# A change to a kernel

A Trainium2 kernel in raw Bass. Each change is traced through the code before it is run; then its result is given, and at the end why.

## The inputs

From the reference program:

~~~python
D_MODEL = 1024
BATCH = 1
SEQ = 1024
DEPTH = 1
DEC_BATCH = 8
DEC_SEQ = 8
PAST_LEN = 8192
PAGE_SIZE = 128
D_MIX = D_MODEL
RG_WIDTH = D_MIX // 2
RG_HEADS = 8
RG_HEAD_DIM = RG_WIDTH // RG_HEADS
CONV_WIDTH = 4
RG_C = 8.0
GLA_WIDTH = D_MIX - RG_WIDTH
GLA_HEADS = 4
GLA_DV = GLA_WIDTH // GLA_HEADS
GLA_DK = GLA_DV // 2
GLA_KEY_WIDTH = GLA_HEADS * GLA_DK
GLA_GATE_RANK = 16
GLA_GATE_NORMALIZER = 16.0
GLA_CHUNK = 32
D_FF = 2816
N_MEM = 256
XA_HEADS = 4
XA_HEAD_DIM = D_MODEL // XA_HEADS
EPS = 1e-6
OFF_RG_X = 0
OFF_RG_Y = OFF_RG_X + RG_WIDTH
OFF_Q = OFF_RG_Y + RG_WIDTH
OFF_K = OFF_Q + GLA_KEY_WIDTH
OFF_V = OFF_K + GLA_KEY_WIDTH
OFF_G = OFF_V + GLA_WIDTH
OFF_A = OFF_G + GLA_WIDTH
D_IN = OFF_A + GLA_GATE_RANK
kernel_name = "hymba_rglru_gla_macaron_memxattn_step"
~~~

The reference program's inputs, by name, type and shape:

~~~text
x_prompt: float32 [1, 1024, 1024]
x_sample: float32 [8, 8, 1024]
cache_mem_k: float32 [8, 256, 4, 256]
cache_mem_v: float32 [8, 256, 4, 256]
state_conv: float32 [8, 3, 512]
state_rglru: float32 [8, 512]
state_gla: float32 [8, 4, 64, 128]
mem_prompt: float32 [1, 256, 1024]
ffn1_norm: float32 [1024]
ffn1_w_gate: float32 [1024, 2816]
ffn1_w_up: float32 [1024, 2816]
ffn1_w_down: float32 [2816, 1024]
mix_norm: float32 [1024]
w_in: float32 [1024, 2576]
conv_w: float32 [4, 512]
conv_b: float32 [512]
rg_w_a: float32 [8, 64, 64]
rg_b_a: float32 [8, 64]
rg_w_x: float32 [8, 64, 64]
rg_b_x: float32 [8, 64]
rg_lambda: float32 [512]
rg_out_norm: float32 [512]
gla_w_a2: float32 [16, 256]
gla_b_a2: float32 [256]
gla_out_norm: float32 [128]
w_out: float32 [1024, 1024]
xattn_norm: float32 [1024]
mem_norm: float32 [1024]
w_cq: float32 [1024, 1024]
w_ck: float32 [1024, 1024]
w_cv: float32 [1024, 1024]
w_co: float32 [1024, 1024]
ffn2_norm: float32 [1024]
ffn2_w_gate: float32 [1024, 2816]
ffn2_w_up: float32 [1024, 2816]
ffn2_w_down: float32 [2816, 1024]
final_norm: float32 [1024]
~~~

## The kernel

This version passes the check below. Parts that the changes do not touch are left out, as marked.

~~~python
from contextlib import ExitStack
import concourse.bass as bass
from concourse import mybir
P = 128
D = 1024
KT = D // P
FF = 2816
FT = FF // P
SEQ, NSEQ, TS = 1024, 8, 8
SAMPLE = NSEQ * TS
TOK = SEQ + SAMPLE
MEM = 256
HEADS = 4
RANK = 16
CH = 32
# ... lines 16 to 18 left out
NMAX = 384
NPROMPT = [384, 384, 256]
TT = NMAX // P
# ... lines 22 to 29 left out
V_BA, V_BX, V_LAM, V_BA2 = 73, 77, 81, 85
NV = 87
C_ONES, C_ID, C_ROW, C_M32, C_M8, C_SCAN, C_SCAN2 = 0, 128, 256, 264, 392, 456, 840
NC_A = 256
NCONST = 1160
# ... lines 35 to 50 left out
        self.kind, self.n, self.groups, self.rows, self.N, self.outs = kind, n, groups, rows, N, outs
# ... lines 52 to 66 left out
    before = list(NORMS.values())
# ... lines 68 to 77 left out
TURN = {}
# ... lines 79 to 162 left out
def program(nc, a, out):
# ... lines 164 to 166 left out
    with ctx:
        def at(name, shape, offset, dtype=F32):
            offset = (offset + 31) // 32 * 32
            size = 4
            for s in shape[1:]:
                size *= s
            assert offset + size <= end, (name, offset + size - end)
            return nc.alloc_sbuf_tensor_at(name, shape, dtype, offset=offset), offset + size
# ... lines 175 to 179 left out
        vec, o = at("vec", [P, NV + 1], o)
        rgc, o = at("rgc", [P, 8, 4], o)
# ... lines 182 to 188 left out
        yb, _ = at("yb", [P, KT, TOK], operands)
# ... lines 190 to 194 left out
        frow, _ = at("frow", [P, 4, TOK], o)
# ... lines 196 to 204 left out
        S, _ = at("S", [P, 8, 2, P], hole_hi)
        qm, q = at("qm", [P, 2, KT, SAMPLE], hole_hi)
        pt0, _ = at("pt0", [P, 2 * HEADS, P], q)
        cmix, q = at("cmix", [P, NCONST - NC_A], hole_lo)
        pt1, _ = at("pt1", [P, 2 * HEADS, P], q)
# ... lines 210 to 214 left out
        pr, _ = at("pr", [P, 2, HEADS, MEM], hole_raw)
# ... lines 216 to 218 left out
        xn_lo, o2 = at("xn_lo", [P, KT, NMAX], o, F32R)
        o = o2
        mo_hi, o2 = at("mo_hi", [P, KT, NMAX], o, F32R)
        B, q = at("B", [P, 2, NMAX], o)
        s0_b, _ = at("s0_b", [P, 2, 2, P], q)
        I, _ = at("I", [P, 4, NMAX], o + 4 * 4 * NMAX)
        o = o2
        mo_lo, o2 = at("mo_lo", [P, KT, NMAX], o, F32R)
        s0_a, _ = at("s0_a", [P, NSEQ - 2, 2, P], o)
        Z, q = at("Z", [P, 2, NMAX], o)
        E_, _ = at("E_", [P, 2, NMAX], q)
        T_, _ = at("T_", [P, 4, NMAX], o + 4 * 4 * NMAX)
        osb, _ = at("osb", [P, 4, NMAX], o + 4 * 4 * NMAX)
        qa, _ = at("qa", [P, KT, NMAX], o)
        o = o2
        region = o
        xbuf, o = at("xbuf", [P, 4, 3 + NMAX], o)
        xs, o = at("xs", [P, 4, NSEQ, 3 + TS], o)
        ybuf, o = at("ybuf", [P, 4, NMAX], o)
        kmem, o2 = at("kmem", [P, KT, MEM], region)
        memx, _ = at("memx", [P, KT, MEM], o2)
        vmem, o2 = at("vmem", [P, 2, D], o2)
        o = max(o, o2)
        union = o
        gg, o = at("gg", [P, 4, NMAX], o)
        vt, o = at("vt", [P, TT, 4 * P], o)
# ... lines 245 to 247 left out
        hcar, o = at("hcar", [P, 4, 1], o)
        h0, o = at("h0", [P, 4, NSEQ], o)
        h0a, o = at("h0a", [P, 4, NSEQ], o)
        hlast, o = at("hlast", [P, 4, 1 + NSEQ], o)
        temps = o
# ... lines 253 to 261 stand in the diff
        mx, o = at("mx", [P, 2, 4, HEADS], o)
        ps = ctx.enter_context(nc.psum_tensor("ps", [P, 8, 512], F32))
        ones, ident = cst[:, C_ONES:C_ONES + P], cst[:, C_ID:C_ID + P]
        def mixc(c0, n):
            return cmix[:, c0 - NC_A:c0 - NC_A + n]
        def sem(name):
# ... lines 268 to 281 left out
        lam_done, wal_done = sem("lam_done"), sem("wal_done")
# ... lines 283 to 286 left out
        kdm_done, max_done, pr_done, ohi_done, qm_done, ss_done, sv_done = [
            sem(k) for k in ("kdm_done", "max_done", "pr_done", "ohi_done", "qm_done", "ss_done", "sv_done")]
# ... lines 289 to 291 left out
        def bank(*key):
            return ps[:, TURN[key][0], :]
        def fill_wait(eng, *key):
            b, used, _ = TURN[key]
            if used:
                eng.wait_ge(bank_free[b], used)
        def full_wait(eng, *key):
            b, _, filled = TURN[key]
# ... lines 300 to 304 left out
        def read_wait(eng, *key):
            b, used, _ = TURN[key]
            eng.wait_ge(bank_free[b], used + 1)
        def tokens(n):
            return slice(OFFS[n], OFFS[n] + NS[n])
        def s0(b):
            return s0_a[:, b] if b < NSEQ - 2 else s0_b[:, b - NSEQ + 2]
        def norm_source(kind, n, q):
# ... lines 313 to 317 left out
            return (memx if kind == "mem" else x)[:, 4 * q:4 * q + 4, slice(0, N) if kind == "mem" else tokens(n)]
        GATE_UP_STEPS = 6 * ITS
        DOWNS = 3 * KT * ITS
        def wait_source(eng, kind, n):
# ... lines 322 to 327 left out
            elif kind == "glo":
                for t in range(TT):
                    for e in range(2):
                        read_wait(eng, "o", n, t, e)
# ... lines 332 to 342 left out
        def _(sp):
# ... lines 344 to 346 left out
            sp.dma_start(cst[:, :], a["consts"][:, 0:NC_A]).then_inc(const_in, 16)
            sp.dma_start(vec[:, 0:NV], a["vectors"]).then_inc(const_in, 16)
# ... lines 349 to 376 left out
            for t in range(MIX_TILES):
                if t == 4:
                    sp.wait_ge(down_done, DOWNS)
                    sp.dma_start(cmix[:, :], a["consts"][:, NC_A:NCONST]).then_inc(mix_in, 16)
# ... lines 381 to 386 left out
                if t == FIRST["memk", 0] + 3:
# ... lines 388 to 390 left out
                    for j in range(4):
                        sp.dma_start(out["conv_s"][:, j, :, :], xs[:, j, :, TS:TS + 3]).then_inc(stored, 16)
# ... lines 393 to 402 left out
                if t == FIRST["memk", 0] + 7:
                    for b in range(NSEQ):
                        read_wait(sp, "kvs", b)
                    read_wait(sp, "kv", 2, 1, 3)
                    sp.dma_start(out["s_s"][:, 0:NSEQ - 2], s0_a[:, :, :, :]).then_inc(states_stored, 16)
                    sp.dma_start(out["s_s"][:, NSEQ - 2:NSEQ], s0_b[:, :, :, :]).then_inc(states_stored, 16)
                    sp.dma_start(out["s_p"], S[:, (SEQ // CH) % 8, :, :]).then_inc(states_stored, 16)
# ... lines 410 to 419 left out
            for n in range(3):
                p = NORMS["fin", n]
                for h in range(2):
                    if h == 0:
                        sp.wait_ge(normed, p.out0 + 1)
                    else:
                        read_wait(sp, "rb", "fin", n, 0)
# ... lines 427 to 430 left out
        def _(pool):
# ... lines 432 to 445 left out
        def _(act):
            chain = [0]
            def link(ins):
                chain[0] += 1
                ins.then_inc(act_chain, 1)
                act.wait_ge(act_chain, chain[0])
            def prep(slot_, uses):
                act.wait_ge(raw_in[slot_], 16 * uses)
                nc.scalar.activation(w_hi_sb[:, slot_, :], raw[:, slot_, :], ACT.Copy).then_inc(w_hi, 1)
# ... lines 455 to 474 left out
            def norm_root(kind, n):
                p = NORMS[kind, n]
                read_wait(act, "st", kind, n)
# ... lines 478 to 482 left out
            def ffn(f):
                kinds = (("ffn1", "mix"), ("ffn2", "fin"))[f]
                def step(q0, s, first):
                    _, n = ffn_step(first, s)
# ... lines 487 to 531 left out
                        if f == 0:
                            for t in range(3):
                                mix_prep(t)
                        norm(kinds[1], 0)
                body(0, True, False)
                with act.Fori(1, ITS - 1) as it:
# ... lines 538 to 555 stand in the diff
                    if j == 4:
                        act.wait_ge(wal_done, 2)
                    for i in range(4):
                        full_wait(act, "gate", n, 4 * (j - 4) + i)
                        dst, bias = ((R, V_BA), (I, V_BX))[j - 4]
                        ins = nc.scalar.activation(dst[:, i, 0:N], bank("gate", n, 4 * (j - 4) + i)[:, 0:N], ACT.Sigmoid,
                                                   bias=vec[:, bias + i:bias + i + 1])
                        release(ins, "gate", n, 4 * (j - 4) + i)
                if j == 6:
                    act.wait_ge(lam_done, 4)
                    for i in range(8):
                        read_wait(act, "gate", n, i)
                    for i in range(4):
                        nc.scalar.activation(T_[:, i, 0:N], R[:, i, 0:N], ACT.Tanh, scale=rgc[:, 5, i:i + 1])
                if j == 7:
                    for i in range(4):
                        ins = nc.scalar.activation(R[:, i, 0:N], R[:, i, 0:N], ACT.Exp, scale=rgc[:, 6, i:i + 1])
# ... lines 573 to 578 left out
            def gla_act(n):
                N = NS[n]
                read_wait(act, "z", n, 0)
                read_wait(act, "z", n, 1)
                link(nc.scalar.activation(E_[:, :, 0:N], Z[:, :, 0:N], ACT.Abs))
                link(nc.scalar.activation(E_[:, :, 0:N], E_[:, :, 0:N], ACT.Exp, scale=-1.0))
                nc.scalar.activation(E_[:, :, 0:N], E_[:, :, 0:N], ACT.Ln, bias=1.0).then_inc(soft_done, 1)
            def gla_exp(n):
                N = NS[n]
                act.wait_ge(b_out, n + 1)
                nc.scalar.activation(E_[:, :, 0:N], B[:, :, 0:N], ACT.Exp, scale=-1.0 / 16).then_inc(eneg_done, 1)
                act.wait_ge(db_out, n + 1)
                nc.scalar.activation(Z[:, :, 0:N], Z[:, :, 0:N], ACT.Exp, scale=1.0 / 16)
                nc.scalar.activation(B[:, :, 0:N], B[:, :, 0:N], ACT.Exp, scale=1.0 / 16).then_inc(edb_done, 1)
            def gla_gate(n):
                N = NS[n]
                act.wait_ge(evicted, FIRST["gla", n] + 12)
                nc.scalar.activation(gg[:, :, 0:N], gg[:, :, 0:N], ACT.Silu).then_inc(silug_done, 1)
# ... lines 597 to 603 stand in the diff
                for e in range(2):
                    full_wait(act, "o", n, t, e)
                    ins = nc.scalar.activation(osb[:, e:4:2, t * P:t * P + w],
                                               bank("o", n, t, e)[:, 0:2 * P].rearrange("p (a i) -> p a i", a=2)[:, :, 0:w], ACT.Copy)
                    release(ins, "o", n, t, e)
            for n in range(3):
# ... lines 610 to 675 left out
            def softmax(n, t):
# ... lines 677 to 679 left out
                if i >= 2:
                    full_wait(act, "pt", (i - 2) // TT, (i - 2) % TT, 1)
# ... lines 682 to 693 left out
            def out_hi(n, t):
                w = P if NPROMPT[n] > t * P else SAMPLE
                if w == P:
                    for q in range(2):
                        full_wait(act, "pv", n, t, q)
                        nc.scalar.activation(mo_hi[:, 4 * q:4 * q + 4, t * P:t * P + P],
                                             bank("pv", n, t, q)[:, :].rearrange("p (a i) -> p a i", a=4), ACT.Copy).then_inc(ohi_done, 1)
# ... lines 701 to 735 left out
        def _(dve):
            chain = [0]
            def link(ins):
                chain[0] += 1
                ins.then_inc(dve_chain, 1)
                dve.wait_ge(dve_chain, chain[0])
# ... lines 742 to 750 left out
            def norm_diag(kind, n, g):
# ... lines 752 to 755 left out
                nc.vector.tensor_tensor(diag[:, d % 2, 0:p.T, :], ident.rearrange("p (a i) -> p a i", a=1).to_broadcast([P, p.T, P]),
                                        st[:, 2, g * p.T:(g + 1) * p.T].rearrange("p (a i) -> p a i", i=1).to_broadcast([P, p.T, P]),
                                        ALU.mult).then_inc(diag_done, 1)
            def norm_sum(kind, n, q):
# ... lines 760 to 762 left out
                nc.vector.tensor_tensor(sq[:, 0, 0:p.N], sq[:, 0, 0:p.N], sq[:, 1, 0:p.N], ALU.add).then_inc(summed, 1)
# ... lines 764 to 770 left out
            def norm_rows(kind, n, between=None):
# ... lines 772 to 775 left out
                for half in range(p.groups * p.rows // 4):
                    for r in range(4):
# ... lines 778 to 788 left out
                        if row % p.rows == p.rows - 1:
                            release(ins, "rb", kind, n, g)
                            read_wait(dve, "rb", kind, n, g)
# ... lines 792 to 803 left out
                    rows = slice(4 * half, 4 * half + 4)
# ... lines 805 to 837 left out
            def ffn(f):
                G, X, Q = f * GATE_UP_STEPS, f * DOWNS, 3 * KT
                kinds = (("ffn1", "mix"), ("ffn2", "fin"))[f]
                def body(it, first, last=False):
                    q0 = 6 * it
                    for s in range(6):
# ... lines 844 to 860 left out
                        nc.vector.tensor_tensor(hf[:, s % 2, 0:N], sil[:, s % 2, 0:N], ps[:, b + 1, 0:N], ALU.mult).then_inc(h_done, 1)
# ... lines 862 to 868 left out
                    for n in range(3):
                        def add(m):
# ... lines 871 to 874 left out
                            nc.vector.scalar_tensor_tensor(out=x[:, m, tokens(n)], in0=ps[:, m % 4, 0:NS[n]], scalar=0.5,
                                                           in1=x[:, m, tokens(n)], op0=ALU.mult, op1=ALU.add).then_inc(x_added, 1)
                        if last and n == 1:
                            norm_sum(kinds[1], 0, 0)
                        if last and n == 2:
                            norm_head(kinds[1], 0, (1,))
                            for m in range(4):
                                add(m)
                            if f:
                                norm_sum("fin", 1, 0)
                            norm_wait_free(kinds[1], 0)
                            norm_rows(kinds[1], 0, lambda: [add(m) for m in range(4, KT)])
                        else:
                            for m in range(KT):
                                add(m)
                body(0, True)
# ... lines 891 to 910 stand in the diff
                N = NS[n]
                dve.wait_ge(tile_done, t + 1)
                src = ps[:, t % RING, 0:N]
                if kind == "rg":
                    if j < 4:
                        np_ = NPROMPT[n]
                        if n == 2:
                            nc.vector.tensor_copy(xs[:, j, :, 3:3 + TS], ps[:, t % RING, np_:N].rearrange("p (b t) -> p b t", t=TS))
# ... lines 919 to 928 left out
                else:
                    ins = nc.vector.tensor_tensor(x[:, j, tokens(n)], x[:, j, tokens(n)], src, ALU.add)
                ins.then_inc(evicted, 1)
            def evict_values(n):
                t = FIRST["gla", n]
                dve.wait_ge(tile_done, t + 4)
                for i in range(TT):
                    w = min(P, NS[n] - i * P)
                    if w < P:
                        nc.vector.memset(vt[w:P, i, :], 0.0)
                    ins = nc.vector.tensor_copy(vt[0:w, i, :], ps[0:w, i, :])
                ins.then_inc(evicted, 4)
            def rg_conv(n):
# ... lines 942 to 945 left out
                for tap in range(4):
                    for j in range(4):
                        w = vec[:, V_CW + 4 * tap + j:V_CW + 4 * tap + j + 1]
                        parts = [(xc[:, j, 0:np_], xbuf[:, j, tap:tap + np_])]
                        if n == 2:
                            parts.append((xc[:, j, np_:N].rearrange("p (b t) -> p b t", t=TS), xs[:, j, :, tap:tap + TS]))
                        for dst, src in parts:
                            if tap == 0:
                                ins = nc.vector.tensor_scalar(dst, src, w, vec[:, V_CB + j:V_CB + j + 1], ALU.mult, ALU.add)
                            else:
                                ins = nc.vector.scalar_tensor_tensor(out=dst, in0=src, scalar=w, in1=dst, op0=ALU.mult, op1=ALU.add)
                    if tap < 3:
                        link(ins)
                ins.then_inc(conv_done, 1)
                if n < 2:
                    dve.wait_ge(conv_done, n + 1)
                    link(nc.vector.tensor_copy(xbuf[:, :, 0:3], xbuf[:, :, np_:np_ + 3]))
            def rg_vec(n, j):
                N, np_ = NS[n], NPROMPT[n]
                if j == 7:
                    dve.wait_ge(decay_done, n + 1)
                    link(nc.vector.tensor_tensor(I[:, :, 0:N], I[:, :, 0:N], xc[:, :, 0:N], ALU.mult))
                    link(nc.vector.tensor_tensor(xc[:, :, 0:N], R[:, :, 0:N], R[:, :, 0:N], ALU.mult))
                    nc.vector.scalar_tensor_tensor(out=T_[:, :, 0:N], in0=xc[:, :, 0:N], scalar=1.0, in1=T_[:, :, 0:N],
                                                   op0=ALU.add, op1=ALU.mult).then_inc(mult_ready, 1)
                if j == 9:
                    dve.wait_ge(root_mult, n + 1)
                    link(nc.vector.tensor_tensor(I[:, :, 0:N], I[:, :, 0:N], T_[:, :, 0:N], ALU.mult))
                    if n == 2:
                        starts_a = R[:, :, np_:N].rearrange("p j (b t) -> p j b t", t=TS)[:, :, :, 0]
                        starts_u = I[:, :, np_:N].rearrange("p j (b t) -> p j b t", t=TS)[:, :, :, 0]
                        link(nc.vector.tensor_tensor(h0a[:, :, :], starts_a, h0[:, :, :], ALU.mult))
                        link(nc.vector.tensor_tensor(starts_u, starts_u, h0a[:, :, :], ALU.add))
                        link(nc.vector.memset(starts_a, 0.0))
# ... lines 980 to 985 left out
                    else:
                        nc.vector.tensor_copy(hlast[:, :, 0:1], xc[:, :, np_ - 1:np_])
                        nc.vector.tensor_copy(hlast[:, :, 1:], xc[:, :, np_ + TS - 1:N:TS])
                if j == 10:
                    dve.wait_ge(y_done, n + 1)
                    nc.vector.tensor_tensor(I[:, :, 0:N], xc[:, :, 0:N], ybuf[:, :, 0:N], ALU.mult).then_inc(rg_out, 1)
            def low_rank(n):
                N = NS[n]
                full_wait(dve, "low", n)
                ins = nc.vector.tensor_copy(al[:, 0:N], bank("low", n)[0:RANK, 0:N])
                release(ins, "low", n)
            def z_vec(n):
                N = NS[n]
                for j in range(2):
                    full_wait(dve, "z", n, j)
                    ins = nc.vector.tensor_scalar(Z[:, j, 0:N], bank("z", n, j)[:, 0:N], vec[:, V_BA2 + j:V_BA2 + j + 1], None, ALU.add)
# ... lines 1002 to 1004 left out
            def gla_cumsum(n):
                N, np_ = NS[n], NPROMPT[n]
                dve.wait_ge(soft_done, n + 1)
                link(nc.vector.scalar_tensor_tensor(out=Z[:, :, 0:N], in0=Z[:, :, 0:N], scalar=0.0, in1=E_[:, :, 0:N],
                                                    op0=ALU.min, op1=ALU.subtract))
                mask = mixc(C_SCAN2, N) if n == 2 else mixc(C_SCAN, N)
                for j in range(2):
                    ins = nc.vector.tensor_tensor_scan(B[:, j, 0:N], mask, Z[:, j, 0:N], 0.0, ALU.mult, ALU.add)
                ins.then_inc(b_out, 1)
                dve.wait_ge(b_out, n + 1)
                for lo, hi, c in [(0, np_, CH)] + ([(np_, N, TS)] if n == 2 else []):
# ... lines 1016 to 1020 left out
            def gla_scaled(n):
# ... lines 1022 to 1025 left out
                link(nc.vector.tensor_tensor(kd[:, :, 0:N], qk[:, 2:4, 0:N], Z[:, :, 0:N], ALU.mult))
                nc.vector.tensor_tensor(qk[:, 2:4, 0:N], qk[:, 2:4, 0:N], E_[:, :, 0:N], ALU.mult)
                nc.vector.scalar_tensor_tensor(out=qk[:, 0:2, 0:N], in0=qk[:, 0:2, 0:N], scalar=0.125, in1=B[:, :, 0:N],
                                               op0=ALU.mult, op1=ALU.mult).then_inc(qk_out, 1)
            def gla_scores(n, t):
                i = TT * n + t
                prompt = NPROMPT[n] > t * P
                w = P if prompt else SAMPLE
                mask = (mixc(C_M32, P) if prompt else mixc(C_M8, SAMPLE))[0:w, :].rearrange("p (a i) -> p a i", a=1).to_broadcast([w, 2, w])
                for e in range(2):
                    full_wait(dve, "at", n, t, e)
                    if i >= 2:
                        full_wait(dve, "o", (i - 2) // TT, (i - 2) % TT, e)
                    if w < P:
                        nc.vector.memset(AT[w:P, i % 2, 2 * e:2 * e + 2, 0:w], 0.0)
                    ins = nc.vector.tensor_tensor(AT[0:w, i % 2, 2 * e:2 * e + 2, 0:w],
                                                  bank("at", n, t, e)[0:w, 0:2 * w].rearrange("p (a i) -> p a i", a=2), mask, ALU.mult)
                    release(ins, "at", n, t, e)
            def gla_states(n, t, lo=0, hi=P // CH):
                tile = TT * n + t
                for c in range(lo, hi):
                    g = 4 * tile + c
                    full_wait(dve, "kv", n, t, c)
                    if g + 1 >= 8:
                        old = (g + 1 - 8) // 4
                        full_wait(dve, "o", old // TT, old % TT, 1)
                    for p in range(2):
                        for e in range(2):
                            rows = slice(64 * e, 64 * e + 64)
                            col = t * P + (c + 1) * CH - 1
                            ins = nc.vector.scalar_tensor_tensor(
                                out=S[rows, (g + 1) % 8, p, :], in0=S[rows, g % 8, p, :], scalar=B[rows, p, col:col + 1],
# ... lines 1058 to 1068 stand in the diff
                    for p in range(2):
                        for e in range(2):
                            rows = slice(64 * e, 64 * e + 64)
                            col = NPROMPT[2] + TS * b + TS - 1
                            ins = nc.vector.scalar_tensor_tensor(
                                out=s0(b)[rows, p, :], in0=s0(b)[rows, p, :], scalar=B[rows, p, col:col + 1],
                                in1=bank("kvs", b)[rows, (2 * p + e) * P:(2 * p + e + 1) * P], op0=ALU.mult, op1=ALU.add)
                    release(ins, "kvs", b)
            def gla_tile(n, t):
                gla_scores(n, t)
                if NPROMPT[n] > t * P:
                    gla_states(n, t)
# ... lines 1081 to 1092 stand in the diff
                z_vec(n)
                for j in range(4, 12):
                    evict("gla", n, j)
                    if n < 2 and j in (5, 10):
                        norm_sum("mix", n + 1, j // 10)
                    if j == 6:
# ... lines 1099 to 1122 left out
                    norm_rows("glo", n)
                    evict("rg", n + 1, 6)
                    evict("rg", n + 1, 7)
                    rg_conv(n + 1)
                else:
                    norm_sum("mem", 0, 0)
# ... lines 1129 to 1135 stand in the diff
                    evict("memk", 0, 0)
                    evict("memk", 0, 1)
                    gla_sample_states(0, 4)
                    evict("memk", 0, 2)
                    gla_sample_states(4, NSEQ)
                    evict("memk", 0, 3)
# ... lines 1142 to 1159 left out
            def row_max(n, t):
                w = P if NPROMPT[n] > t * P else SAMPLE
                i = TT * n + t
                for q in range(2):
                    full_wait(dve, "sc", n, t, q)
                    ins = nc.vector.tensor_reduce(mx[0:w, i % 2, 0, 2 * q:2 * q + 2],
                                                  bank("sc", n, t, q)[0:w, :].rearrange("p (a m) -> p a m", a=2), AX.X, ALU.max)
                link(ins)
                nc.vector.tensor_scalar(mx[0:w, i % 2, 1, :], mx[0:w, i % 2, 0, :], -1.0 / 16, None, ALU.mult).then_inc(max_done, 1)
            def normalise(n, t):
                w = P if NPROMPT[n] > t * P else SAMPLE
                i = TT * n + t
                for q in range(2):
                    read_wait(dve, "sc", n, t, q)
                link(nc.vector.reciprocal(mx[0:w, i % 2, 3, :], mx[0:w, i % 2, 2, :]))
                for h in range(HEADS):
                    ins = nc.vector.tensor_scalar(pr[0:w, i % 2, h, :], pr[0:w, i % 2, h, :], mx[0:w, i % 2, 3, h:h + 1], None, ALU.mult)
                ins.then_inc(pr_done, 1)
            def out_lo(n, t):
                w = P if NPROMPT[n] > t * P else SAMPLE
                m = 4 if w == P else 8
                for q in range(2 if w == P else 1):
                    key = ("pv", n, t, q) if w == P else ("ot", 2)
                    dve.wait_ge(ohi_done, 2 * (TT * n + t) + q + 1)
                    ins = nc.vector.tensor_tensor(mo_lo[:, 4 * q:4 * q + m, t * P:t * P + w],
                                                  bank(*key)[:, 0:m * w].rearrange("p (a i) -> p a i", a=m),
                                                  mo_hi[:, 4 * q:4 * q + m, t * P:t * P + w].bitcast(F32), ALU.subtract)
                    release(ins, *key)
            def sample_probs():
                for q in range(2):
                    read_wait(dve, "pt", 2, 2, q)
                link(nc.vector.memset(qm[:, :, :, :], 0.0))
                for b in range(NSEQ):
                    if b >= 2:
                        dve.wait_ge(sv_done, b - 1)
                        link(nc.vector.memset(qm[:, b % 2, :, TS * (b - 2):TS * (b - 1)], 0.0))
                    c = slice(TS * b, TS * b + TS)
                    nc.vector.tensor_copy(qm[:, b % 2, :, c], pt[(3 * TT - 1) % 2][:, :, c]).then_inc(qm_done, 1)
            def sample_queries(lo, hi):
                if lo == 0:
                    dve.wait_ge(evicted, FIRST["cq", 2] + 8)
                    link(nc.vector.memset(qm[:, :, :, :], 0.0))
                for b in range(lo, hi):
                    if b >= 2:
                        dve.wait_ge(ss_done, b - 1)
                        link(nc.vector.memset(qm[:, b % 2, :, TS * (b - 2):TS * (b - 1)], 0.0))
                    c = NPROMPT[2] + TS * b
                    nc.vector.tensor_copy(qm[:, b % 2, :, TS * b:TS * b + TS], qa[:, :, c:c + TS]).then_inc(qm_done, 1)
# ... lines 1208 to 1245 left out
        def _(pe):
# ... lines 1247 to 1282 left out
            def ffn(f):
# ... lines 1284 to 1335 left out
            def tile(t, k4, hi, lo, N, norm_of=None):
# ... lines 1337 to 1339 left out
                for k in range(KT):
                    if norm_of and k in (0, 4):
                        pe.wait_ge(normed, NORMS[norm_of].out0 + k // 4 + 1)
                    c = slice(k * P, k * P + P)
# ... lines 1344 to 1354 left out
            def token_tiles(first, hi, lo, N):
                pe.wait_ge(evicted, first)
                for k4 in range(4):
                    pe.wait_ge(w_lo, FFN_TILES + first + k4 + 1)
                    for kk in range(2):
                        k = 2 * k4 + kk
                        c = slice(kk * 512, kk * 512 + 512)
                        for i in range((N + P - 1) // P):
                            r = slice(i * P, min(N, i * P + P))
# ... lines 1364 to 1368 left out
            def gates(n):
                N = NS[n]
                pe.wait_ge(conv_done, n + 1)
                for j in range(8):
                    fill_wait(pe, "gate", n, j)
                    filled(nc.tensor.matmul(bank("gate", n, j)[:, 0:N], bd[:, j, :], xc[:, j % 4, 0:N], start=True, stop=True), "gate", n, j)
            def low_rank(n):
# ... lines 1376 to 1379 left out
                for k in range(KT):
                    ins = split_mm(bank("low", n)[0:RANK, 0:N], w_al_hi[:, k, :], w_al_lo[:, k, :], xn_hi[:, k, 0:N], xn_lo[:, k, 0:N],
                                   k == 0, k == KT - 1)
                filled(ins, "low", n)
            def decay_logits(n):
                N = NS[n]
                read_wait(pe, "low", n)
                for j in range(2):
                    fill_wait(pe, "z", n, j)
                    filled(nc.tensor.matmul(bank("z", n, j)[:, 0:N], w_a2[:, j * P:j * P + P], al[:, 0:N], start=True, stop=True), "z", n, j)
            def gla_a(n, t):
                prompt = NPROMPT[n] > t * P
                w = P if prompt else SAMPLE
                cols = slice(t * P, t * P + w)
                if t == 0:
                    pe.wait_ge(qk_out, n + 1)
                fill_wait(pe, "kdt", n, t)
                for p in range(2):
                    ins = nc.tensor.transpose(bank("kdt", n, t)[0:w, p * P:p * P + P], kd[:, p, cols], ident)
                filled(ins, "kdt", n, t)
                for e in range(2):
                    rows = slice(64 * e, 64 * e + 64)
                    fill_wait(pe, "at", n, t, e)
                    for p in range(2):
                        ins = nc.tensor.matmul(bank("at", n, t, e)[0:w, p * w:p * w + w], qk[rows, 2 + p, cols], qk[rows, p, cols],
                                               start=True, stop=True)
                    filled(ins, "at", n, t, e)
# ... lines 1407 to 1417 stand in the diff
                w = P if prompt else SAMPLE
                tile = TT * n + t
                for e in range(2):
                    rows = slice(64 * e, 64 * e + 64)
                    fill_wait(pe, "o", n, t, e)
                    read_wait(pe, "at", n, t, e)
                    if prompt:
                        read_wait(pe, "kv", n, t, 2)
                    else:
                        pe.wait_ge(s0_in, 32)
                    dst = bank("o", n, t, e)
                    for p in range(2):
                        h = 2 * p + e
                        nc.tensor.matmul(dst[:, p * P:p * P + w], vt[:, t, h * P:h * P + P], AT[:, tile % 2, 2 * e + p, 0:w],
                                         start=True, stop=False)
                        if prompt:
                            for c in range(P // CH):
                                s = slice(t * P + c * CH, t * P + (c + 1) * CH)
                                ins = nc.tensor.matmul(dst[:, p * P + c * CH:p * P + (c + 1) * CH], S[rows, (4 * tile + c) % 8, p, :],
                                                       qk[rows, p, s], start=False, stop=(c == P // CH - 1))
                        else:
                            for b in range(NSEQ):
                                s = slice(t * P + TS * b, t * P + TS * b + TS)
                                ins = nc.tensor.matmul(dst[:, p * P + TS * b:p * P + TS * b + TS], s0(b)[rows, p, :],
# ... lines 1442 to 1453 stand in the diff
            ffn(0)
            pe.wait_ge(x_added, DOWNS)
            tiles(FIRST["rg", 0], 2, xn_hi, xn_lo, NS[0], ("mix", 0))
            for n in range(3):
                low_rank(n)
                token_tiles(FIRST["gla", n], xn_hi, xn_lo, NS[n])
# ... lines 1460 to 1564 left out
            def attend(n, t):
                prompt = NPROMPT[n] > t * P
                i = TT * n + t
                for q in range(2):
                    read_wait(pe, "pt", n, t, q)
# ... lines 1570 to 1598 left out
            def sample_transpose():
                for q in range(2):
                    read_wait(pe, "pv", 2, 2, q)
                fill_wait(pe, "ot", 2)
                for f in range(KT):
                    ins = nc.tensor.transpose(bank("ot", 2)[:, f * SAMPLE:(f + 1) * SAMPLE],
                                              pr[0:SAMPLE, (3 * TT - 1) % 2, f // 2, (f % 2) * P:(f % 2 + 1) * P], ident[0:SAMPLE, 0:SAMPLE])
                filled(ins, "ot", 2)
            for n in range(3):
# ... lines 1608 to 1624 left out
                for t in range(TT):
                    for q in range(2):
                        if t:
                            read_wait(pe, "sc", n, t, q)
                        if NPROMPT[n] > t * P:
                            read_wait(pe, "pv", n, t, q)
                        elif q == 0:
                            read_wait(pe, "ot", 2)
# ... lines 1633 to 1637 left out
            ffn(1)
# ... lines 1639 to 1642 left out
def kernel(**inputs):
    import numpy as np
    import concourse.bacc as bacc
    from concourse.bass_utils import run_bass_kernel_spmd
    i = {k: np.asarray(v) for k, v in inputs.items()}
    f32 = np.float32
# ... lines 1649 to 1656 left out
    rg, q, k, v, g, low = np.split(w_in, [1024, 1280, 1536, 2048, 2560], axis=1)
    mix_tiles = np.concatenate([tiles(rg), wide(v), tiles(q), tiles(k), tiles(g), tiles(i["w_out"]), tiles(i["w_ck"]), wide(i["w_cv"]),
                                tiles(i["w_cq"]), tiles(i["w_co"])])
    vectors = np.concatenate([cols(i["ffn1_norm"]), cols(i["mix_norm"]), cols(i["mem_norm"]), cols(i["xattn_norm"]), cols(i["ffn2_norm"]),
# ... lines 1661 to 1663 left out
    gates = np.zeros((P, 8, P), f32)
    for j in range(4):
        for h in range(2):
            s = slice(64 * h, 64 * h + 64)
            gates[s, j, s] = i["rg_w_a"][2 * j + h]
            gates[s, 4 + j, s] = i["rg_w_x"][2 * j + h]
    consts = np.zeros((P, NCONST), f32)
# ... lines 1671 to 1677 stand in the diff
    t = np.arange(NS[2])
    consts[:, C_SCAN2:C_SCAN2 + NS[2]] = np.where(t < NPROMPT[2], t % CH != 0, t % TS != 0)
    def heads(s):
        return s.reshape(-1, 2, 2, 64, P).transpose(2, 3, 0, 1, 4).reshape(P, -1, 2, P)
    given = {
        "x": np.concatenate([i["x_prompt"].reshape(SEQ, D), i["x_sample"].reshape(SAMPLE, D)]).T,
        "consts": consts, "vectors": vectors, "gates": gates, "mix_tiles": mix_tiles,
# ... lines 1685 to 1692 left out
    for f in (1, 2):
        given[f"ffn{f}_gate"] = tiles(i[f"ffn{f}_w_gate"])
        given[f"ffn{f}_up"] = tiles(i[f"ffn{f}_w_up"])
        given[f"ffn{f}_down"] = i[f"ffn{f}_w_down"].reshape(FT, P, D)
    nc = bacc.Bacc("TRN2", target_bir_lowering=False, num_devices=1)
    arrays, a, out = {}, {}, {}
    for name, v in given.items():
        arrays[f"in_{name}"] = np.ascontiguousarray(v)
# ... lines 1701 to 1710 left out
    return (y[:SEQ].reshape(1, SEQ, D), y[SEQ:].reshape(NSEQ, TS, D),
# ... lines 1712 to 1714 left out
~~~

## The check

Each version is built for the chip and then run in the instruction-level simulator with its race detector on. The run must end, and the outputs must be finite and agree with the reference within bounds. A version can fail by a data race, a semaphore race, a deadlock, NaN or inf, wrong values, a read of memory that it has not written, or a refusal by the build. The simulator fills memory that was never written with NaN and refuses most reads of bytes that still belong to an earlier tile.

## Change 1, to the kernel above

~~~diff
--- before.py
+++ after.py
@@ -253,9 +253,8 @@
         xc, o = at("xc", [P, 4, NMAX], o)
         R, o = at("R", [P, 4, NMAX], o)
         o2 = temps
-        kdt, o2 = at("kdt", [P, TT, 2 * P], o2)
+        kdt, o2 = at("kdt", [P, 4, 2 * P], o2)
         AT, o2 = at("AT", [P, 2, 4, P], o2)
-        kdm, _ = at("kdm", [P, 4, 2 * P], o2)
         kd, o2 = at("kd", [P, 2, NMAX], o2)
         o = union
         kc, o = at("kc", [P, 3, 2 * D], o)
@@ -538,18 +537,18 @@
                     body(it, False, False)
                 body(ITS - 1, False, True)
             act.wait_ge(const_in, 32)
+            ffn(0)
             lam = vec[:, V_LAM:V_LAM + 4]
             link(nc.scalar.activation(rgc[:, 0, :], lam, ACT.Abs))
             nc.scalar.activation(rgc[:, 1, :], rgc[:, 0, :], ACT.Exp, scale=-1.0).then_inc(lam_done, 1)
-            act.wait_ge(lam_done, 2)
-            nc.scalar.activation(rgc[:, 3, :], rgc[:, 2, :], ACT.Ln).then_inc(lam_done, 1)
-            ffn(0)
             for t in range(8):
                 mix_prep(FIRST["rg", 0] + t + 3)
                 if t == 4:
                     act.wait_ge(mix_in, 16 * 5)
                     nc.scalar.activation(w_al_hi[:, :, :], R[:, 0, 0:KT * RANK].rearrange("p (k r) -> p k r", k=KT), ACT.Copy)\
                       .then_inc(wal_done, 1)
+            act.wait_ge(lam_done, 2)
+            nc.scalar.activation(rgc[:, 3, :], rgc[:, 2, :], ACT.Ln).then_inc(lam_done, 1)
             def rg_act(n, j):
                 N = NS[n]
                 if j in (4, 5):
@@ -597,7 +596,9 @@
             def gla_keys(n, t):
                 w = min(P, NS[n] - t * P)
                 full_wait(act, "kdt", n, t)
-                ins = nc.scalar.activation(kdt[0:w, t, :], bank("kdt", n, t)[0:w, 0:2 * P], ACT.Copy)
+                mask = mixc(C_ROW + (0 if w == P else 4), 4)
+                for c in range(4):
+                    ins = nc.scalar.activation(kdt[0:w, c, :], bank("kdt", n, t)[0:w, 0:2 * P], ACT.Copy, scale=mask[0:w, c:c + 1])
                 release(ins, "kdt", n, t)
             def gla_outs(n, t):
                 w = min(P, NS[n] - t * P)
@@ -891,20 +892,6 @@
                 with dve.Fori(1, ITS - 1) as it:
                     body(it, False)
                 body(ITS - 1, False, True)
-            dve.wait_ge(lam_done, 1)
-            nc.vector.tensor_scalar(rgc[:, 2, :], rgc[:, 1, :], 1.0, None, ALU.add).then_inc(lam_done, 1)
-            dve.wait_ge(lam_done, 3)
-            link(nc.vector.tensor_scalar(rgc[:, 4, :], rgc[:, 2, :], -1.0, None, ALU.add))
-            link(nc.vector.tensor_scalar(rgc[:, 5, :], rgc[:, 4, :], 0.0, None, ALU.is_equal))
-            link(nc.vector.tensor_tensor(rgc[:, 4, :], rgc[:, 4, :], rgc[:, 5, :], ALU.add))
-            link(nc.vector.tensor_tensor(rgc[:, 3, :], rgc[:, 3, :], rgc[:, 5, :], ALU.add))
-            link(nc.vector.reciprocal(rgc[:, 6, :], rgc[:, 4, :]))
-            link(nc.vector.tensor_tensor(rgc[:, 3, :], rgc[:, 3, :], rgc[:, 6, :], ALU.mult))
-            link(nc.vector.tensor_tensor(rgc[:, 3, :], rgc[:, 3, :], rgc[:, 1, :], ALU.mult))
-            link(nc.vector.tensor_scalar(rgc[:, 4, :], vec[:, V_LAM:V_LAM + 4], -1.0, 0.0, ALU.mult, ALU.max))
-            link(nc.vector.tensor_tensor(rgc[:, 3, :], rgc[:, 3, :], rgc[:, 4, :], ALU.add))
-            link(nc.vector.tensor_scalar(rgc[:, 5, :], rgc[:, 3, :], 8.0, None, ALU.mult))
-            nc.vector.tensor_scalar(rgc[:, 6, :], rgc[:, 3, :], -8.0, None, ALU.mult).then_inc(lam_done, 1)
             ffn(0)
             def evict(kind, n, j):
                 t = FIRST[kind, n] + j
@@ -1058,11 +1045,6 @@
                                 in1=bank("kv", n, t, c)[rows, (2 * p + e) * P:(2 * p + e + 1) * P], op0=ALU.mult, op1=ALU.add)
                     release(ins, "kv", n, t, c)
                     read_wait(dve, "kv", n, t, c)
-            def gla_sample_keys():
-                read_wait(dve, "kdt", 2, 2)
-                for b in range(4):
-                    ins = nc.vector.tensor_scalar(kdm[0:SAMPLE, b, :], kdt[0:SAMPLE, 2, :], mixc(C_ROW, 4)[0:SAMPLE, b:b + 1], None, ALU.mult)
-                ins.then_inc(kdm_done, 1)
             def gla_sample_states(lo, hi):
                 for b in range(lo, hi):
                     full_wait(dve, "kvs", b)
@@ -1081,12 +1063,26 @@
             dve.wait_ge(down_done, DOWNS)
             nc.vector.memset(S[:, 0, :, :], 0.0)
             link(nc.vector.memset(xbuf[:, :, 0:3], 0.0))
+            dve.wait_ge(lam_done, 1)
+            nc.vector.tensor_scalar(rgc[:, 2, :], rgc[:, 1, :], 1.0, None, ALU.add).then_inc(lam_done, 1)
             for j in range(8):
                 evict("rg", 0, j)
             dve.wait_ge(wal_done, 1)
             nc.vector.tensor_tensor(w_al_lo[:, :, :], R[:, 0, 0:KT * RANK].rearrange("p (k r) -> p k r", k=KT),
                                     w_al_hi[:, :, :].bitcast(F32), ALU.subtract).then_inc(wal_done, 1)
             rg_conv(0)
+            dve.wait_ge(lam_done, 3)
+            link(nc.vector.tensor_scalar(rgc[:, 4, :], rgc[:, 2, :], -1.0, None, ALU.add))
+            link(nc.vector.tensor_scalar(rgc[:, 5, :], rgc[:, 4, :], 0.0, None, ALU.is_equal))
+            link(nc.vector.tensor_tensor(rgc[:, 4, :], rgc[:, 4, :], rgc[:, 5, :], ALU.add))
+            link(nc.vector.tensor_tensor(rgc[:, 3, :], rgc[:, 3, :], rgc[:, 5, :], ALU.add))
+            link(nc.vector.reciprocal(rgc[:, 6, :], rgc[:, 4, :]))
+            link(nc.vector.tensor_tensor(rgc[:, 3, :], rgc[:, 3, :], rgc[:, 6, :], ALU.mult))
+            link(nc.vector.tensor_tensor(rgc[:, 3, :], rgc[:, 3, :], rgc[:, 1, :], ALU.mult))
+            link(nc.vector.tensor_scalar(rgc[:, 4, :], vec[:, V_LAM:V_LAM + 4], -1.0, 0.0, ALU.mult, ALU.max))
+            link(nc.vector.tensor_tensor(rgc[:, 3, :], rgc[:, 3, :], rgc[:, 4, :], ALU.add))
+            link(nc.vector.tensor_scalar(rgc[:, 5, :], rgc[:, 3, :], 8.0, None, ALU.mult))
+            nc.vector.tensor_scalar(rgc[:, 6, :], rgc[:, 3, :], -8.0, None, ALU.mult).then_inc(lam_done, 1)
             for n in range(3):
                 low_rank(n)
                 evict_values(n)
@@ -1129,7 +1125,6 @@
                     gla_tile(n, 1)
                     norm_head("mem", 0, (1,))
                     gla_tile(n, 2)
-                    gla_sample_keys()
                     norm_wait_free("mem", 0)
                     norm_rows("mem", 0)
                     dve.wait_ge(stored, 16 * 6)
@@ -1407,11 +1402,10 @@
                 if prompt:
                     read_wait(pe, "kdt", n, t)
                     for c in range(P // CH):
-                        rows = slice(c * CH, c * CH + CH)
                         fill_wait(pe, "kv", n, t, c)
                         for p in range(2):
-                            ins = nc.tensor.matmul(bank("kv", n, t, c)[:, 2 * p * P:2 * (p + 1) * P], kdt[rows, t, p * P:p * P + P],
-                                                   vt[rows, t, 2 * p * P:2 * (p + 1) * P], start=True, stop=True)
+                            ins = nc.tensor.matmul(bank("kv", n, t, c)[:, 2 * p * P:2 * (p + 1) * P], kdt[:, c, p * P:p * P + P],
+                                                   vt[:, t, 2 * p * P:2 * (p + 1) * P], start=True, stop=True)
                         filled(ins, "kv", n, t, c)
             def gla_b(n, t):
                 prompt = NPROMPT[n] > t * P
@@ -1442,12 +1436,12 @@
                                                        qk[rows, p, s], start=False, stop=(b == NSEQ - 1))
                     filled(ins, "o", n, t, e)
             def gla_sample_kv(lo, hi):
-                pe.wait_ge(kdm_done, 1)
+                read_wait(pe, "kdt", 2, 2)
                 for b in range(lo, hi):
                     rows = slice(32 * (b // 4), 32 * (b // 4) + 32)
                     fill_wait(pe, "kvs", b)
                     for p in range(2):
-                        ins = nc.tensor.matmul(bank("kvs", b)[:, 2 * p * P:2 * (p + 1) * P], kdm[rows, b % 4, p * P:p * P + P],
+                        ins = nc.tensor.matmul(bank("kvs", b)[:, 2 * p * P:2 * (p + 1) * P], kdt[rows, b % 4, p * P:p * P + P],
                                                vt[rows, 2, 2 * p * P:2 * (p + 1) * P], start=True, stop=True)
                     filled(ins, "kvs", b)
             pe.wait_ge(const_in, 32)
@@ -1671,7 +1665,8 @@
     r, c = np.arange(P)[:, None], np.arange(P)[None, :]
     consts[:, C_ONES:C_ONES + P] = 1
     consts[:, C_ID:C_ID + P] = r == c
-    consts[:, C_ROW:C_ROW + 4] = r // TS % 4 == np.arange(4)
+    consts[:, C_ROW:C_ROW + 4] = r // CH == np.arange(4)
+    consts[:, C_ROW + 4:C_ROW + 8] = r // TS % 4 == np.arange(4)
     consts[:, C_M32:C_M32 + P] = (r // CH == c // CH) & (r <= c)
     consts[:, C_M8:C_M8 + SAMPLE] = ((r // TS == c // TS) & (r <= c))[:, 0:SAMPLE]
     consts[:, C_SCAN:C_SCAN + NMAX] = np.arange(NMAX) % CH != 0
~~~

### Trace

1. The diff, in order.
 - SBUF layout: `kdt` goes from `[P, TT, 2 * P]` to `[P, 4, 2 * P]`, `kdm` goes away, and `AT` and `kd` shift.
 - ACT: the `lam` Abs and Exp move behind `ffn(0)`; the Ln moves behind the eight `mix_prep` trips.
 - ACT `gla_keys`: four masked copies into `kdt[0:w, c, :]` replace one into `kdt[0:w, t, :]`.
 - DVE: the lambda block leaves the front; its head now follows the memsets and its tail follows `rg_conv(0)`.
 - DVE: `gla_sample_keys` and its call are removed.
 - PE: the kv matmuls contract 128 rows of `kdt[:, c]`; `gla_sample_kv` waits on the "kdt" release and reads `kdt`.
 - Host: columns `C_ROW..C_ROW+3` hold the chunk mask, `C_ROW+4..C_ROW+7` the sample mask.

2. Bytes relative to `temps`. Before: `kdt` 0-3072, `AT` 3072-7168, `kd` 7168-10240, `kdm` 7168-11264. After: `kdt` 0-4096, `AT` 4096-8192, `kd` 8192-11264. `xc` is 0-6144 and `R` 6144-12288. The furthest end is still 11264, below the 12288 of `R`, so this block does not grow.

3. Does the shift make a new overlap in time? `AT` and `kdt` overlaid `xc` already, and `AT` and `kd` overlaid `R`. `kd` is written on DVE in `gla_scaled`, and ACT writes `kdt` only after PE has transposed `kd`, behind `qk_out`. The placement of `rg_vec` against `gla_scaled` is in left-out lines. The printed overlays need `xc` and `R` retired before the GLA temporaries both before and after. In the other direction, `rg_conv(n + 1)` follows `norm_rows("glo", n)`, and the source wait of that norm covers the read of every "o" bank of n; those matmuls come after the kv matmuls in the PE queue. The printed lines give no new unordered pair.

4. `kdt` has lost its tile index. Can ACT overwrite it for tile t+1 while PE still reads tile t? Take n=0. `gla_a(0, 0)` issues the transposes, the at matmuls, then the kv matmuls for c=0..3, which read `kdt[:, c]`. `gla_a(0, 1)` later issues `nc.tensor.transpose(...)` and `filled(ins, "kdt", n, t)`. ACT starts its write only after `full_wait(act, "kdt", n, t)`. By the Trainium skill's page on TensorE, matmuls start and complete in program order, and a transpose is a matmul. The increment for tile 1 therefore implies that the kv reads of tile 0 are over. The same holds from (0,2) to (1,0), and from (2,1) to (2,2). Tile (2,2) is the last writer, and `gla_sample_kv` reads its data. That order closes the hazard although the buffer is single.

5. Is one release enough for four writes? `ins` is the c=3 activation, and `release` hangs on it. The Trainium skill's PSUM page calls the ScalarE queue strict FIFO and says that engine-attached updates fire on completion. The four are independent of each other, and the release of the last stands behind the other three. PE does `read_wait(pe, "kdt", n, t)` before the first kv matmul, so both the bank read and all four slices are covered.

6. Is the mask written before ACT reads it? `cmix` begins at `NC_A = 256 = C_ROW`, so `mixc(256, 4)` is columns 0-3 and `mixc(260, 4)` columns 4-7; `C_M32 = 264` leaves exactly eight columns. Its DMA raises `mix_in`, and ACT has `act.wait_ge(mix_in, 16 * 5)` in the t == 4 trip, well before `gla_keys`. The other `mix_in` increments are left out. DVE reads the same `cmix` for its scans, and its printed ordering to that load runs through `wal_done`, which ACT raises after that very wait. The operand is an fp32 `[w, 1]` scale in SBUF, which the ScalarE page allows as a per-partition pointer; `rgc[:, 5, i:i + 1]` is the same form. That page says nothing against a pointer scale with Copy.

7. Mask values. Prompt, w=128: slice c keeps rows 32c..32c+31, so the 128-row product with `vt[:, t]` equals the old product over `rows`. Zero times data needs finite data: all 128 rows of `vt` are copied for prompt tiles, including n=2 t=0,1, and the kdt bank holds 128 transposed rows. Sample, n=2 t=2: NS is 320, so w = min(128, 64) = 64 and the mask is `r // 8 % 4`. For b=0, rows 0-31 of slice 0 keep 0-7; b=5 uses rows 32-63 of slice 1 and keeps 40-47; b=7 keeps 56-63. All lie inside the 64 written rows.

8. The removed DVE block carried `read_wait(dve, "kdt", 2, 2)` and `kdm_done`. Does anything else lean on them? PE now takes the kdt release directly. DVE later does `full_wait(dve, "kvs", b)` before using the results, and PE reached those matmuls only after the same release. No printed wait on `kdm_done` remains.

9. `lam_done` by hand. ACT finishes `ffn(0)`, links Abs, and Exp gives 1. DVE finishes `ffn(0)` and the memsets, waits for 1 and raises 2. ACT runs eight preps, waits for 2, and Ln raises 3. DVE evicts eight tiles, finishes `w_al_lo` and the convolution, waits for 3, and its last scalar op raises 4. `rg_act` j == 6 waits for 4. Each increment follows a wait for the preceding value, so no other increment can meet a wait.

10. Can this cycle? DVE at `lam_done >= 1` needs ACT through `ffn(0)`, including `norm("mix", 0)`; the DVE share of that norm is issued inside its own `ffn(0)`. ACT in the preps may need PE to consume tiles, which needs evictions; DVE starts those after 1, which ACT gives before the first of these preps. DVE needs `wal_done >= 1`, raised at t == 4, ahead of ACT's wait for 2. DVE's wait for 3 stands behind its `wal_done` increment and `conv_done`, so PE's low-rank matmuls are not held. No cycle appears.

11. Same-engine neighbours. `rgc[:, 2]` is written without a link, but its increment to 2 precedes Ln and the value 3 that DVE waits for before rereading it. `rgc[:, 1]` is ordered by the wait for 1. The tail keeps every `link`, and its final increment follows the linked write of `rgc[:, 5]`. `rgc` and `vec` sit in the persistent area, and the later `rg_act` uses of `rgc` need it there too.

12. Weighing. The riskiest new access is the ACT write of the single `kdt` over slices that PE read for the previous tile; `full_wait(act, "kdt", n, t)` behind in-order kv matmuls closes it. The residue is the hidden overlay users and the pointer scale on Copy. The forecast is a pass.

Verdict before the run: it passes the check (chance of passing: 83 in 100).

### Result

The version passed the check.

## Why change 1 passed

A near version deadlocked:

~~~text
DeadlockException: Deadlock detected!
simulate(): machine quiescent with 55 timeline(s) still parked — deadlock:
  core 0 I-199: parked on SemWait { wait: SyncWait { sync_type: semaphore, id: 107, ant_name: Some("w_lo"), wait_mode: sem_ge_imm, wait_value: Some(70), wait_reg: None }, receive_overhead_ns: 0 }
  core 0 I-2539: parked on SemWait { wait: SyncWait { sync_type: semaphore, id: 123, ant_name: Some("tile_done"), wait_mode: sem_ge_imm, wait_value: Some(4), wait_reg: None }, receive_overhead_ns: 7 }
[cut]
~~~

From that version to this one:

~~~diff
--- before.py
+++ after.py
@@ -542,6 +542,4 @@
             link(nc.scalar.activation(rgc[:, 0, :], lam, ACT.Abs))
             nc.scalar.activation(rgc[:, 1, :], rgc[:, 0, :], ACT.Exp, scale=-1.0).then_inc(lam_done, 1)
-            act.wait_ge(lam_done, 2)
-            nc.scalar.activation(rgc[:, 3, :], rgc[:, 2, :], ACT.Ln).then_inc(lam_done, 1)
             for t in range(8):
                 mix_prep(FIRST["rg", 0] + t + 3)
@@ -550,4 +548,6 @@
                     nc.scalar.activation(w_al_hi[:, :, :], R[:, 0, 0:KT * RANK].rearrange("p (k r) -> p k r", k=KT), ACT.Copy)\
                       .then_inc(wal_done, 1)
+            act.wait_ge(lam_done, 2)
+            nc.scalar.activation(rgc[:, 3, :], rgc[:, 2, :], ACT.Ln).then_inc(lam_done, 1)
             def rg_act(n, j):
                 N = NS[n]
@@ -1064,4 +1064,6 @@
             nc.vector.memset(S[:, 0, :, :], 0.0)
             link(nc.vector.memset(xbuf[:, :, 0:3], 0.0))
+            dve.wait_ge(lam_done, 1)
+            nc.vector.tensor_scalar(rgc[:, 2, :], rgc[:, 1, :], 1.0, None, ALU.add).then_inc(lam_done, 1)
             for j in range(8):
                 evict("rg", 0, j)
@@ -1070,6 +1072,4 @@
                                     w_al_hi[:, :, :].bitcast(F32), ALU.subtract).then_inc(wal_done, 1)
             rg_conv(0)
-            dve.wait_ge(lam_done, 1)
-            nc.vector.tensor_scalar(rgc[:, 2, :], rgc[:, 1, :], 1.0, None, ALU.add).then_inc(lam_done, 1)
             dve.wait_ge(lam_done, 3)
             link(nc.vector.tensor_scalar(rgc[:, 4, :], rgc[:, 2, :], -1.0, None, ALU.add))
~~~

The easiest place to break was the `lam_done` handshake, moved among the eight `mix_prep` trips and the evictions. Both queues run in order, so a wait placed ahead of work the other side needs closes a cycle when the awaited increment stands behind the use of that work.

In the near version ACT did `act.wait_ge(lam_done, 2)` before `for t in range(8)`, while DVE raised 2 only after all of `evict("rg", 0, j)`, `dve.wait_ge(wal_done, 1)` and `rg_conv(0)`. `ffn(0)` had prepared mix tiles 0 to 2 only. The message shows one wait on `w_lo` for 70, SP's before its load of mix tile 7 (PE's for tile 3 has the same value), and one on `tile_done` for 4, which fits `dve.wait_ge(tile_done, t + 1)` at t = 3. ACT stood at 2 and made no further tile. `wal_done`, raised at t == 4, was out of reach too.

Here DVE does `dve.wait_ge(lam_done, 1)` and raises 2 before its first eviction, and ACT waits for 2 only after the eight preps. By the printed order either move alone breaks this cycle; neither was run alone. The rule comes from the code: an increment must not stand behind work that its waiter has still to feed.

The single `kdt` holds too: `full_wait(act, "kdt", n, t)` follows a transpose issued after the previous tile's kv matmuls, and the Trainium skill's TensorE page says that matmuls complete in program order.

The trace in hindsight. The forecast was right. Step 10 decided it: it put DVE's increment before the evictions, ACT's wait for 2 after the `wal_done` increment, and DVE's wait for 3 behind `conv_done`. Step 9 counted the values 1 to 4 correctly, and step 4 closed the reuse of `kdt`.

The bytes of step 2 recount to the same ends, 11264 and 12288, and the mask rows of step 7 hold.

Step 3 rested on left-out lines for the overlays, step 6 for the other `mix_in` increments, and step 10 for what the preps wait on. The result settles in the simulator the doubts about the overlay and the pointer scale on `ACT.Copy`. It settles nothing about the chip.

To carry over. When a two-engine handshake is moved in among producer and consumer loops, list what each engine must still issue before its increment, and check that none of it needs work that the other engine has queued behind its wait.
